# A change to a kernel

A Trainium2 kernel in raw Bass. Each change is traced through the code before it is run; then its result is given, and at the end why.

## The inputs

From the reference program:

~~~python
D_MODEL = 1024
BATCH = 1
SEQ = 256
DEPTH = 2
GRID_W = 64
CTX_LEN = 256
N_MIXERS = 2
N_A = (DEPTH + 1) // 2
N_B = DEPTH // 2
D_MIX = D_MODEL
CHUNK = 128
CM_GROUPS = 8
CM_GROUP_DIM = D_MIX // CM_GROUPS
SSM_GROUP = 16
SSM_GROUPS = D_MIX // SSM_GROUP
SSM_STATE = 64
PEER_HEADS = 8
PEER_KEYS = 128
PEER_EXPERTS = PEER_KEYS * PEER_KEYS
PEER_TOPK = 16
PEER_DKEY = 512
PEER_DHALF = PEER_DKEY // 2
PEER_BLOCK = 128
N_MOD = 6
EPS = 1e-6
CHUNK_2 = 64
QBLOCK = 128
N_A_2 = DEPTH // 2
N_B_2 = DEPTH - N_A_2
FOX_HEADS = 16
FOX_HEAD_DIM = 64
FOX_WIDTH = FOX_HEADS * FOX_HEAD_DIM
MLA_HEADS = 16
MLA_NOPE = 128
MLA_ROPE = 64
MLA_V = 128
KV_LORA = 256
Q_LORA = 768
ROPE_THETA = 10000.0
D_FF = 2816
CONV_W = 3
_drawn_inputs = setup_inputs
def setup_inputs(seed=0):
    out = dict(first_inputs(seed))
    for name, value in second_inputs(seed + 1).items():
        if name != "x":
            out[name + "_2"] = value
    return out
def setup_inputs(seed=0):
    import zlib
    import numpy as np
    out = dict(_drawn_inputs(seed))
    spreads = {}
    factors = {'ctx': 8.0,
     'c_ctx': 8.0,
     'ada_b': 2.832,
     'norm1_g': 7.885,
     'norm2_g': 8.0,
     'final_g': 2.759,
     'cm_ln_g': 8.0,
     'cm_ln_b': 8.0,
     'cm_b_s': 8.0,
     'ssm_lam_re': 8.0,
     'ssm_lam_im': 3.269,
     'ssm_log_step': 4.484,
     'ssm_b_re': 4.671,
     'ssm_b_im': 4.797,
     'ssm_c_re': 4.796,
     'ssm_c_im': 4.724,
     'peer_w_q': 3.276,
     'peer_keys': 3.295,
     'peer_u': 3.658,
     'peer_v': 3.252,
     'fox_norm_2': 8.0,
     'kv_in_norm_2': 8.0,
     'kv_norm_2': 8.0,
     'mla_norm_2': 8.0,
     'q_norm_2': 8.0,
     'ffn_norm_2': 4.926,
     'ffn_conv_b_2': 8.0,
     'final_norm_2': 2.839}
    for name, (base, spread) in spreads.items():
        noise = np.random.default_rng([zlib.crc32(name.encode()), seed]).standard_normal(out[name].shape)
        drawn = base * np.exp(spread * noise) if base else spread * noise
        out[name] = __import__('jax').numpy.asarray(drawn.astype(out[name].dtype))
    for name, factor in factors.items():
        out[name] = (out[name] * factor).astype(out[name].dtype)
    return out
~~~

## The kernel

This version passes the check below. Parts that the changes do not touch are left out, as marked.

~~~python
import math
from contextlib import ExitStack
import numpy as np
import concourse.bass as bass
from concourse import mybir
ALU = mybir.AluOpType
ACT = mybir.ActivationFunctionType
F32 = mybir.dt.float32
U32 = mybir.dt.uint32
F22 = mybir.dt.float32r
HIGH = 0xFFFFF000
AX_X = mybir.AxisListType.X
ds = bass.ds
P = 128
D = 1024
KT = D // P
SEQ = 256
TOK = 2 * SEQ
# ... lines 19 to 21 left out
GRID_W = 64
BLK = 2048
COLS = BLK // KT
SLOTS = 4
HEADS, KEYS, TOPK, DHALF = 8, 128, 16, 256
EXPERTS = KEYS * KEYS
RING = 8
# ... lines 29 to 50 left out
    def __init__(self, sem, credit=0):
        self.sem, self.total, self.credit = sem, credit, credit
# ... lines 53 to 56 left out
class Chain:
    def __init__(self, sem):
        self.sem, self.n, self.it, self.per = sem, 0, None, 0
    def link(self, eng, ins):
        self.n += 1
        ins.then_inc(self.sem, 1)
        eng.wait_ge(self.sem, self.n if self.it is None else self.it * self.per + self.n)
    def enter(self, it, per):
        self.it, self.per, self.start = it, per, self.n
    def leave(self, rounds):
        assert self.n - self.start == self.per, (self.n - self.start, self.per)
        self.n = self.start + self.per * rounds
        self.it = None
# ... lines 70 to 72 left out
def program(nc, t):
    with ExitStack() as ctx:
# ... lines 75 to 86 left out
        HT = sb("HT", [P, KT, TOK])
# ... lines 88 to 90 left out
        with nc.sbuf_tensor("AR", [P, 30208], F32) as whole_arena:
# ... lines 92 to 94 left out
        XP = sb("XP", [P, 2, KT, SEQ], F22)
        GVP = sb("GVP", [P, 2, 2, SEQ], F22)
        PARTS_END = 6144 + 6 * BLK + 2 * KT * SEQ + 4 * SEQ
        PS = ctx.enter_context(nc.psum_tensor("PS", [P, 8, 512], F32))
# ... lines 99 to 107 left out
        def view(off, *dims):
            n = int(np.prod(dims))
            assert off + n <= 30208
            ap = AR[:, off:off + n]
            if len(dims) == 2:
                return ap.rearrange("p (a b) -> p a b", a=dims[0])
            if len(dims) == 3:
                return ap.rearrange("p (a b c) -> p a b c", a=dims[0], b=dims[1])
            if len(dims) == 4:
                return ap.rearrange("p (a b c d) -> p a b c d", a=dims[0], b=dims[1], c=dims[2])
            return ap
# ... lines 119 to 122 left out
        IOTA = CON[:, C_IOTA:C_IOTA + TOPK]
# ... lines 124 to 128 left out
        w_used = [sem(f"w_used{s}") for s in range(SLOTS)]
# ... lines 130 to 143 left out
        pool = Chain(sem("pool_chain"))
# ... lines 145 to 150 left out
        def load(slot, n, src, cols=BLK):
            sp.wait_ge(w_used[slot], n + 1)
# ... lines 153 to 155 left out
        def apart(eng):
            eng.sem_inc(parted, 1)
        def row(ap):
            return ap.partition_broadcast(P)
        def setup():
            in_sem, cs_done = sem("inputs_in"), sem("silu_done")
            CV = SM[:, 24:24 + 2 * KT].rearrange("p (k c) -> p k c", c=2)
            CS = SM[:, 44:44 + 2 * KT].rearrange("p (k c) -> p k c", c=2)
            xr = x_ready.plan(1)
            def sync():
                for one, n in [(one, 1) for one in w_used] + primed_sems:
                    sp.sem_inc(one, n)
                for signal in (sums_taken, u_used, v_used, y_taken, q_saved, s_saved):
# ... lines 169 to 196 left out
        def norm(src, tbs, gain=None, mod=None, dst=None, width=D, junk=None, out_ht=True, ht_off=0, grow=None, keep=False):
# ... lines 198 to 215 left out
            def act_():
# ... lines 217 to 229 left out
                for i, tb in enumerate(tbs):
                    for q in range(halves):
                        m = min(4, kt - 4 * q)
                        a.wait_ge(n_turned.sem, tu + i * halves + q + 1)
                        a.copy(HT[:, 4 * q:4 * q + m, ht_off + i * P:ht_off + (i + 1) * P],
                               PS[:, 4 + (i * halves + q) % 4, 0:m * P].rearrange("p (k t) -> p k t", k=m)).then_inc(n_ht.sem, 1)
            def dve_():
# ... lines 237 to 240 left out
                if mod:
                    for shift, scale in dict.fromkeys(mod):
                        sc = AR[:, scale:scale + D]
                        dve.link(v, v.scalar_tensor_tensor(sc, sc, 1.0, grow, ALU.add, ALU.mult))
                for i, tb in enumerate(tbs):
                    if not keep:
                        v.wait_ge(n_std.sem, sd + i + 1)
                        dve.link(v, v.reciprocal(RSTD[:, i:i + 1], STD[:, i:i + 1]))
                    mul = AR[:, mod[i][1]:mod[i][1] + D] if mod else grow
                    one = v.scalar_tensor_tensor(dst(tb), src(tb), RSTD[:, i:i + 1], mul, ALU.mult, ALU.mult)
                    if mod:
                        dve.link(v, one)
                        one = v.tensor_tensor(dst(tb), dst(tb), AR[:, mod[i][0]:mod[i][0] + D], ALU.add)
                    one.then_inc(n_h.sem, 1)
            def pe_():
                if not out_ht:
                    return
                for i, tb in enumerate(tbs):
                    pe.wait_ge(n_h.sem, hh + i + 1)
                    for q in range(halves):
# ... lines 261 to 263 left out
                        elif ht:
# ... lines 265 to 274 left out
        def turn(src, tbs, kt, ready, ready_at, dst):
# ... lines 276 to 288 left out
            def act_():
                for i, tb in enumerate(tbs):
                    for q in range(halves):
                        b = i * halves + q
                        a.wait_ge(n_turned.sem, tu + b + 1)
                        a.copy(dst(q, i), PS[:, 4 + b % 4, :].rearrange("p (k t) -> p k t", k=4)).then_inc(n_ht.sem, 1)
            return pe_, act_, ht + n * halves
        def linear(w, nblk, ntb, lhs, evac, unroll=4, ht_at=None, kt=KT):
            uw = take([nblk // unroll if s < unroll else 0 for s in range(SLOTS)])
            st = sums_taken.plan(nblk * ntb)
# ... lines 299 to 306 left out
            def pe_():
# ... lines 308 to 310 left out
                with pe.Fori(0, rounds) as r:
                    for s in range(unroll):
                        pe.wait_ge(w_full[s], (r + uw[s] + 1) * 16)
                        pe.wait_ge(sums_taken.sem, r * (unroll * ntb) + (st + (s - 1) * ntb))
                        for tb in range(ntb):
# ... lines 316 to 318 left out
                        mm.then_inc(w_used[s], 1)
            def take_round(eng, r):
                for s in range(unroll):
                    eng.wait_ge(w_used[s], r + uw[s] + 2)
                    for tb in range(ntb):
                        evac(r * unroll + s, tb, bank(s, tb)).then_inc(sums_taken.sem, 1)
            def take_sums(eng, chain=None, per=0, only=None):
# ... lines 326 to 328 left out
                with eng.Fori(0, rounds) as r:
                    if chain:
                        chain.enter(r, per)
                    take_round(eng, r)
                if chain:
                    chain.leave(rounds)
            return sync, pe_, take_sums, st + nblk * ntb
        def add_gated(gate_of, ntb, tmp, cols=COLS):
            def evac(blk, tb, sums):
# ... lines 338 to 341 left out
                dve.link(v, v.tensor_tensor(half, sums, AR[:, ds(blk * cols + gate_of(tb), cols)], ALU.mult))
# ... lines 343 to 351 left out
        def chunk_mixer(ht_at):
            Z = view(12288, 4, 2 * D)
            WS = view(20480, KT, P)
            BS = view(21504, KT)
# ... lines 356 to 369 left out
            turn_pe, turn_act, turn_end = turn(lambda tb: Z[:, tb, D:2 * D], range(4), KT, mixed, lambda i: 8 * (i + 1),
# ... lines 371 to 399 left out
            def dve_():
# ... lines 401 to 408 left out
                for tb in range(4):
                    zv = Z[:, tb, 0:D]
                    v.wait_ge(std_done, tb + 1)
                    dve.link(v, v.reciprocal(RV[:, tb:tb + 1], STDV[:, tb:tb + 1]))
                    dve.link(v, v.tensor_scalar(zv, zv, NMEAN[:, tb:tb + 1], RV[:, tb:tb + 1], ALU.add, ALU.mult))
                    dve.link(v, v.tensor_tensor(zv, zv, LNG, ALU.mult))
                    v.tensor_tensor(zv, zv, LNB, ALU.add).then_inc(v_done, 1)
                v.wait_ge(sums_taken.sem, in_end)
                for tb in range(4):
                    v.wait_ge(mix_done, tb + 1)
                    for h in range(KT):
# ... lines 420 to 424 left out
            def pe_():
                in_pe()
                pe.wait_ge(par_in, li + 64)
                for tb in range(4):
# ... lines 429 to 431 left out
                    for h in range(KT):
# ... lines 433 to 439 left out
        u_full = [sem(f"u_full{s}") for s in range(RING)]
        v_full = [sem(f"v_full{s}") for s in range(RING)]
        u_used, v_used = Signal(sem("u_used"), RING), Signal(sem("v_used"), RING)
        keys_in, q_saved = Signal(sem("keys_in")), Signal(sem("q_saved"), 2)
        q_sums = Signal(sem("q_sums"))
        s_sums, s_saved = Signal(sem("s_sums")), Signal(sem("s_saved"), 2)
        ids_ready, top_shift, exp_done = Signal(sem("ids_ready")), Signal(sem("top_shift")), Signal(sem("exp_done"))
# ... lines 447 to 449 left out
        def peer(layer, ntb, ht_at):
            T = ntb * P
            UB = view(12288, RING, D)
            VB = [view(i * D, D) for i in range(4)] + [view((6 + i) * D, D) for i in range(4)]
            KEY = view(20480, HEADS, 4, KEYS)
            QT = view(24576, 4, TOK)
# ... lines 456 to 458 left out
            OH = view(28416, 2, TOPK, TOPK)
            DIAG = view(4 * D, 4, P)
            YG = view(10 * D, D)
            at = 64
            TV, IXF, TAB, K12 = (SM[:, at + 32 * i:at + 32 * (i + 1)].rearrange("p (h k) -> p h k", h=2) for i in range(4))
            TI = SM[:, 192:224].bitcast(U32).rearrange("p (h k) -> p h k", h=2)
            TABU = SM[:, 224:256].bitcast(U32).rearrange("p (h k) -> p h k", h=2)
            TS, EX = view(28928, 4, TOPK), view(28992, 4, TOPK)
            TC = SM[:, 272:288].bitcast(U32)
            NTOP, SUM = view(29056, 4), view(29060, 4)
            RSUM = SM[:, 306:307]
            EX2 = view(4 * D + 640, TOPK)
            ACTV = SM[:, 308:372].rearrange("p (t k) -> p t k", t=4)
            GELU = SM[:, 372:436].rearrange("p (t k) -> p t k", t=4)
            GATE = SM[:, 436:500].rearrange("p (t k) -> p t k", t=4)
            WGT = GELU
            IDS = view(4 * D + 512, 4, TOPK).bitcast(U32)
            IDP = view(4 * D + 576, 4, TOPK).bitcast(U32)
            n = HEADS * ntb
            rows_n = n * TOPK
            per_slot = ntb * TOPK // RING
            rb = ring_use[0]
            ring_use[0] += HEADS * per_slot
            uw = take([HEADS, HEADS, 0, 0])
            uu, vu = u_used.plan(rows_n), v_used.plan(rows_n)
            ki = keys_in.plan(16)
            q_first, qs_first = q_sums.plan(HEADS * 2 + 4), q_saved.plan(HEADS * 4 + 4)
            qm, qs = q_first + 4, qs_first + 4
            HALF = T // 2
            sm_, sv = s_sums.plan(n), s_saved.plan(n)
            ir, tsh, ed = ids_ready.plan(n), top_shift.plan(n), exp_done.plan(n)
            gd, wr, dr = gelu_done.plan(n), w_ready.plan(n), diag_ready.plan(rows_n)
            yt = y_taken.plan(n)
            hh = n_h.total
            st = sums_taken.total
            xr = x_ready.plan(1)
            H_ROWS = ntb * TOPK
            def sync():
                sp.wait_ge(n_h.sem, hh)
                sp.dma_start(KEY, t["peer_keys"][layer].rearrange("p h a b k -> p h (a b) k")).then_inc(keys_in.sem, 16)
# ... lines 499 to 504 stand in the diff
                        pe.wait_ge(w_full[j // 2], (h + uw[j // 2] + 1) * 16)
                    pe.wait_ge(q_saved.sem, h * 4 + (qs + j - 1))
# ... lines 507 to 515 stand in the diff
                        if part == 0 and j % 2 == 0:
                            pe.wait_ge(w_full[j // 2], (uw[j // 2] + 1) * 16)
                        pe.wait_ge(q_saved.sem, qs_first + part * 4 + j - 1)
                        for k in range(KT):
                            mm = pe.matmul(PS[:, j % 2, 0:HALF], W[:, j // 2, k * COLS + (j % 2) * P:k * COLS + (j % 2 + 1) * P],
                                           HT[:, k, part * HALF:(part + 1) * HALF], start=(k == 0), stop=(k == KT - 1))
                        mm.then_inc(w_used[j // 2] if part and j % 2 else q_sums.sem, 1)
                    pe.wait_ge(q_saved.sem, qs_first + part * 4 + 4)
                    key_scores(0, range(part * ntb // 2, (part + 1) * ntb // 2))
            def key_scores(h, tbs):
                for tb in tbs:
                    pe.wait_ge(s_saved.sem, h * ntb + (sv + tb - 1))
                    for half in range(2):
                        for c in range(2):
                            mm = pe.matmul(PS[:, 2 + tb % 2, half * KEYS:(half + 1) * KEYS],
                                           QT[:, half * 2 + c, tb * P:(tb + 1) * P],
# ... lines 532 to 540 stand in the diff
                        i = tb * TOPK + k
                        pe.wait_ge(diag_ready.sem, h * H_ROWS + (dr + i + 1))
                        pe.wait_ge(v_full[i % RING], (h * per_slot + (rb + i // RING + 1)) * 16)
                        for c in range(2):
# ... lines 545 to 566 stand in the diff
                        if part and j % 2:
                            a.wait_ge(w_used[j // 2], uw[j // 2] + 2)
                        else:
                            a.wait_ge(q_sums.sem, q_first + (4 + j // 2 if part else j) + 1)
                        a.copy(QT[:, j, part * HALF:(part + 1) * HALF], PS[:, j % 2, 0:HALF]).then_inc(q_saved.sem, 1)
                    save_scores(0, range(part * ntb // 2, (part + 1) * ntb // 2))
# ... lines 573 to 603 stand in the diff
                for j in range(m):
                    last = v.max(vals[j][:, 0:8], src[j])
                dve.link(v, last)
                apart(v)
                for j in range(m):
                    v.max_index(ix[j][:, 0:8], vals[j][:, 0:8], src[j])
                    last = v.match_replace(scratch[j], vals[j][:, 0:8], src[j], NEG)
                dve.link(v, last)
                apart(v)
                for j in range(m):
                    last = v.max(vals[j][:, 8:16], scratch[j])
                dve.link(v, last)
                apart(v)
                for j in range(m):
                    last = v.max_index(ix[j][:, 8:16], vals[j][:, 8:16], scratch[j])
                dve.link(v, last)
            def choose(h, tb):
                v.wait_ge(s_saved.sem, h * ntb + (sv + tb + 1))
# ... lines 622 to 624 left out
                dve.link(v, v.tensor_tensor(CAND.rearrange("p (a b) -> p a b", a=TOPK),
                                            TV[:, 0, :].unsqueeze(2).to_broadcast([P, TOPK, TOPK]),
                                            TV[:, 1, :].unsqueeze(1).to_broadcast([P, TOPK, TOPK]), ALU.add))
# ... lines 628 to 630 left out
                dve.link(v, v.tensor_scalar(TABU[:, 1, :], TC, 15, None, ALU.bitwise_and))
                dve.link(v, v.tensor_copy(TAB, TABU))
                flat = OH.rearrange("p h k j -> p (h k) j")
                dve.link(v, v.tensor_tensor(flat, TAB.rearrange("p h k -> p (h k)").unsqueeze(2).to_broadcast([P, 2 * TOPK, TOPK]),
                                            IOTA.unsqueeze(1).to_broadcast([P, 2 * TOPK, TOPK]), ALU.is_equal))
                dve.link(v, v.tensor_tensor(OH, OH, IXF.unsqueeze(2).to_broadcast([P, 2, TOPK, TOPK]), ALU.mult))
                dve.link(v, v.tensor_reduce(K12.rearrange("p h k -> p (h k)"), flat, AX_X, ALU.add))
                dve.link(v, v.scalar_tensor_tensor(EX2, K12[:, 0, :], float(KEYS), K12[:, 1, :], ALU.mult, ALU.add))
                v.tensor_scalar(IDS[:, tb, :], EX2, float(layer * EXPERTS), None, ALU.add).then_inc(ids_ready.sem, 1)
            def gates(h, tb):
                v.wait_ge(exp_done.sem, h * ntb + (ed + tb + 1))
                dve.link(v, v.reciprocal(RSUM, SUM[:, tb:tb + 1]))
                dve.link(v, v.tensor_scalar(GATE[:, tb, :], EX[:, tb, :], RSUM, None, ALU.mult))
            def add_rows(m):
                h, tb = m
                v.wait_ge(v_used.sem, h * H_ROWS + (vu + (tb + 1) * TOPK))
                gate = MODX[5] if tb < 2 else MODC[5]
                sums = PS[:, 4 + (tb % 2) * 2:6 + (tb % 2) * 2, :].rearrange("p a b -> p (a b)")
                dve.link(v, v.tensor_tensor(YG, sums, gate, ALU.mult))
                v.tensor_tensor(XA[:, tb, :], XA[:, tb, :], YG, ALU.add).then_inc(y_taken.sem, 1)
            def dve_head(h, more, before=True):
                for tb in range(ntb):
                    for k in range(TOPK):
                        i = tb * TOPK + k
                        v.wait_ge(u_full[i % RING], (h * per_slot + (rb + i // RING + 1)) * 16)
                        v.tensor_tensor_reduce(UB[:, i % RING, :], UB[:, i % RING, :], H[:, tb, :], 1.0, 0.0,
                                               ALU.mult, ALU.add, ACTV[:, tb, k:k + 1]).then_inc(u_used.sem, 1)
                    if tb:
                        add_rows((h, tb - 1))
                    elif before:
                        add_rows((h - 1, ntb - 1))
                        gates(h, ntb - 1)
                    v.wait_ge(gelu_done.sem, h * ntb + (gd + tb + 1))
                    v.tensor_tensor(WGT[:, tb, :], GELU[:, tb, :], GATE[:, tb, :], ALU.mult).then_inc(w_ready.sem, 1)
                    if more:
                        if tb:
                            gates(h + 1, tb - 1)
                        choose(h + 1, tb)
            LINKS = 15
            def dve_():
                v.wait_ge(n_h.sem, hh)
                for tb in range(ntb):
                    choose(0, tb)
                    gates(0, tb)
                dve_head(0, True, before=False)
                with v.Fori(1, HEADS - 1) as h:
                    dve.enter(h - 1, ntb * (LINKS + 2 + 1))
                    dve_head(h, True)
                    dve.leave(HEADS - 2)
                dve_head(HEADS - 1, False)
# ... lines 681 to 709 stand in the diff
        A8S = SM[:, 192:320].rearrange("p (r g) -> p r g", r=2)
        mats_stored = Signal(sem("mats_stored"))
        def front(cs_done, CS, load_x):
            at = [N_MOD * DEPTH * D]
            def new(*dims):
                ap = view(at[0], *dims)
                at[0] += int(np.prod(dims))
                return ap
            small = [0]
            HF = HT[:, :, :].rearrange("p k t -> p (k t)")
            def tiny(*dims):
                n = int(np.prod(dims))
                ap = HF[:, small[0]:small[0] + n]
                small[0] += n
                return ap.rearrange("p (a b) -> p a b", a=dims[0]) if len(dims) == 2 else ap.rearrange("p (a b c) -> p a b c", a=dims[0], b=dims[1])
            G_ = GROUPS
            LR, LI, LOGS, STEP, E, MAG, TH, K, RED, SN, CS_, A_R, A_I, DEN, X1, X2, CO_R, CO_I = (tiny(1, G_) for _ in range(18))
            BR, BI, CR, CI, BBR, BBI = (new(G_, GDIM) for _ in range(6))
            T1, T2 = new(G_, GDIM), new(G_, GDIM)
            PR, PI = new(T8 + 1, G_), new(T8 + 1, G_)
            INR, INI, OUTR, OUTI = (new(T8, G_) for _ in range(4))
# ... lines 731 to 796 left out
            def act_():
# ... lines 798 to 805 left out
                with a.Fori(0, NCH) as c:
                    a.wait_ge(ev_added, 1 + c)
                    for j in range(PER):
                        s, n = slot_use(c, j)
                        a.wait_ge(w_used[s], n + 2)
                        a.copy(EV[:, j * COLS:(j + 1) * COLS], PS[0:2, 6 + j % 2, 0:COLS]).then_inc(ev_saved, 1)
                    a.wait_ge(mt_sums, 1 + c + 1)
                    a.wait_ge(mt_out, 1 + c * 16)
                    a.copy(MT.rearrange("p (b g) x -> p b (g x)", b=4), PS[:, 0:4, :]).then_inc(mt_saved, 1)
                    a.wait_ge(k_sums, 1 + c + 1)
                    a.wait_ge(k_out, 1 + c * N_K)
                    a.copy(KS, PS[:, 4, 0:2 * P].rearrange("p (g d x) -> p g d x", g=CG, d=2)).then_inc(k_saved, 1)
# ... lines 818 to 826 left out
            def dve_():
                L = lambda ins: dve.link(v, ins)
# ... lines 829 to 900 left out
                with v.Fori(0, NCH) as c:
                    dve.enter(c, 9)
# ... lines 903 to 924 left out
                    dve.leave(NCH)
            def pe_():
                pe.wait_ge(cs_done, 1)
                with pe.Fori(0, NCH) as c:
                    for j in range(PER):
# ... lines 930 to 932 left out
                        for k in range(KT):
                            mm = pe.matmul(PS[0:2, 6 + j % 2, 0:COLS], CS[:, k, :], W[:, s, k * COLS:(k + 1) * COLS],
                                           start=(k == 0), stop=(k == KT - 1))
                        mm.then_inc(w_used[s], 1)
# ... lines 937 to 950 left out
        def ssm(ht_at):
# ... lines 952 to 984 left out
            def to_h(blk, tb, sums):
                return a.copy(H[:, tb, ds(blk * COLS, COLS)], sums)
            in_sync, in_pe, in_take, in_end = linear(t["ssm_w_in"], 4, 4, lambda k, tb: HT[:, k, tb * P:(tb + 1) * P], to_h, ht_at=ht_at)
            turn_pe, turn_act, turn_end = turn(lambda tb: VAL[:, tb, :], range(2), KT, z_done, lambda i: i + 1,
# ... lines 989 to 994 left out
            def lag_rows(eng, c, u, d, dst, full):
                for s in range(T8):
                    at = d * LAGS + s * GDIM
                    eng.dma_start(dst[u][s * GDIM:(s + 1) * GDIM], lag_scr[:, ds(c * CG, CG), at:at + P]).then_inc(full[u], 16)
            def pool_():
                g.wait_ge(v_sums, 2 + NCH)
                with g.Fori(0, ROUNDS) as r:
                    for u in range(2):
                        g.wait_ge(y_sums, r * 2 + (1 + u))
                        apart(g)
# ... lines 1005 to 1043 left out
            def pe_():
                in_pe()
                def turn_inputs(c, u):
                    pe.wait_ge(uc_cut, c + 1)
                    pe.wait_ge(ut_saved, 1 + c)
                    apart(pe)
# ... lines 1050 to 1062 left out
                def state_round(r, more):
                    for u in range(2):
                        states(r * 2 + u, r, u)
                        if more or u == 0:
# ... lines 1067 to 1087 left out
                with pe.Fori(0, NW // 4) as r:
                    for s in range(4):
                        pe.wait_ge(w_full[s], (r + uw[s] + 1) * 16)
                        pe.wait_ge(sums_taken.sem, r * 8 + (st + (s // 2 - 1) * 4))
                        for tb in range(2):
                            for k in range(KT):
                                mm = pe.matmul(PS[:, s, tb * COLS:(tb + 1) * COLS], HT[:, k, tb * P:(tb + 1) * P],
                                               W[:, s, k * COLS:(k + 1) * COLS], start=(k == 0), stop=(k == KT - 1))
                        mm.then_inc(w_used[s], 1)
            def act_():
                in_take(a)
                def cut_inputs(c, r, u):
                    a.wait_ge(uc_in[u], r * 16 + 16)
                    a.wait_ge(ut_sums, 1 + c)
                    a.copy(UCG[u].rearrange("k g (s c) -> k g s c", s=T8), UC[u].rearrange("k s (g c) -> k g s c", g=CG)).then_inc(uc_cut, 1)
                def save_round(r, more):
                    for u in range(2):
# ... lines 1105 to 1108 left out
                        a.copy(UTST[u], PS[:, 4 + 3 * u, :].rearrange("p (g k) -> p g k", g=CG)).then_inc(ut_saved, 1)
                        if u == 0:
                            cut_inputs(c + 1, r, 1)
                        elif more:
                            cut_inputs(c + 1, r + 1, 0)
                        a.wait_ge(v_sums, 2 + c + 1)
                        for x in range(2):
                            ins = a.copy(V[0:64, :, x, ds(c * CG, CG)].rearrange("p k g -> p g k"), parts(u)[0:64, :, x, :])
# ... lines 1117 to 1122 left out
                with a.Fori(1, NBLK - 1) as j:
                    for h in range(2):
                        a.wait_ge(whole[h], j + 1)
                    a.copy(V[:, ds(j, 1)].rearrange("p a r g -> p (a r) g"), STATE_).then_inc(placed, 1)
                a.wait_ge(placed, NBLK - 1)
                def cut_states(c, u):
                    a.wait_ge(y_sums, 1 + c)
                    a.copy(UTLS[u], UTL[:, ds(c * CG, CG), :]).then_inc(hst_done, 1)
# ... lines 1131 to 1133 left out
                    a.copy(HST[u][0:64], fwd).then_inc(hst_done, 1)
                    a.copy(HST[u][64:P][:, :, :, ::-1], bwd).then_inc(hst_done, 1)
                def save_y(c, r, u):
                    a.wait_ge(y_sums, 2 + c + 1)
                    a.wait_ge(y_out[u], 1 + r * 16)
                    a.copy(YC[u].rearrange("k t (g x) -> k g t x", g=CG)[:, :, ::-1, :],
# ... lines 1140 to 1152 left out
                with a.Fori(0, NW // 4) as r:
                    for s in (1, 3):
                        a.wait_ge(w_used[s], r + uw[s] + 2)
                        a.wait_ge(sums_taken.sem, r * 8 + (st + (s // 2) * 4))
                        a.activation(SG, PS[:, s, :].rearrange("p (t c) -> p t c", t=2), ACT.Sigmoid).then_inc(sg_done, 1)
            def dve_():
# ... lines 1159 to 1198 left out
                for tb in range(2):
                    dve.link(v, v.tensor_tensor(H[:, tb, :], H[:, tb, :], DROW, ALU.mult))
                    v.tensor_tensor(Y[:, tb, :], Y[:, tb, :], H[:, tb, :], ALU.add).then_inc(y_done, 1)
                with v.Fori(0, NW // 4) as r:
                    dve.enter(r, 8)
                    for s in (1, 3):
                        v.wait_ge(sg_done, r * 2 + (s // 2 + 1))
                        v.wait_ge(w_used[s - 1], r + uw[s - 1] + 2)
                        for tb in range(2):
# ... lines 1208 to 1210 left out
                            dve.link(v, v.tensor_tensor(x, PS[:, s - 1, tb * COLS:(tb + 1) * COLS], SG[:, tb, :], ALU.mult))
                            dve.link(v, v.tensor_tensor(x, x, AR[:, ds(col + 2 * D, COLS)], ALU.mult))
                            v.tensor_tensor(dst, dst, x, ALU.add).then_inc(sums_taken.sem, 2)
                    dve.leave(NW // 4)
# ... lines 1215 to 1221 left out
        def fox(ht_at):
# ... lines 1223 to 1229 left out
            FW = view(8192, KT, FOX_H)
# ... lines 1231 to 1241 left out
            turn_pe, turn_act, turn_end = turn(lambda tb: O[:, tb, :], range(2), KT, o_taken, lambda i: 1 + 4 * PAIRS,
# ... lines 1243 to 1258 left out
            def pe_():
                def project(r, s):
# ... lines 1261 to 1263 left out
                    for part in range(2):
                        for k in range(KT):
                            mm = pe.matmul(PS[:, s, part * SEQ:(part + 1) * SEQ], W[:, s, k * COLS + part * P:k * COLS + (part + 1) * P],
                                           HT[:, k, 0:SEQ], start=(k == 0), stop=(k == KT - 1))
                    mm.then_inc(w_used[s], 1)
                    if s == 0:
                        pe.wait_ge(w_full[2], (r + uw[2] + 1) * 16)
                        pe.wait_ge(v_saved, r)
                        for tb in range(2):
                            for k in range(KT):
                                mm = pe.matmul(PS[:, 2, tb * COLS:(tb + 1) * COLS], HT[:, k, tb * P:(tb + 1) * P],
                                               W[:, 2, k * COLS:(k + 1) * COLS], start=(k == 0), stop=(k == KT - 1))
                        mm.then_inc(w_used[2], 1)
                def scores(r, s):
# ... lines 1278 to 1307 left out
                def pe_round(r, more):
                    for s in range(2):
                        scores(r, s)
                        if s == 0:
                            project(r, 1)
                        elif more:
# ... lines 1314 to 1318 left out
                for tb in range(2):
                    for k in range(KT):
                        mm = pe.matmul(PS[:, 7, tb * FOX_H:(tb + 1) * FOX_H], HT[:, k, tb * P:(tb + 1) * P], FW[:, k, :],
                                       start=(k == 0), stop=(k == KT - 1))
# ... lines 1323 to 1329 left out
            def act_():
                def save(r, s):
                    a.wait_ge(w_used[s], r + uw[s] + 2)
                    a.activation(QP[:, s, :], PS[:, s, 0:SEQ], ACT.Copy, scale=FOX_D ** -0.5).then_inc(qk_saved, 1)
                    a.copy(KP[:, s, :], PS[:, s, SEQ:2 * SEQ]).then_inc(qk_saved, 1)
                    if s == 0:
                        a.wait_ge(w_used[2], r + uw[2] + 2)
                        a.copy(VT[:, :, ds(r * COLS, COLS)], PS[:, 2, :].rearrange("p (t c) -> p t c", t=2)).then_inc(v_saved, 1)
# ... lines 1338 to 1346 left out
                def save_turned(r, s):
                    j = r * 2 + s
                    for i in range(2):
                        a.wait_ge(pt_sums, 1 + j * 2 + (i + 1))
                        a.copy(PTB[:, i, :], PS[:, 5 + i, 0:SCORES]).then_inc(pt_saved, 1)
                def act_round(r, more):
                    for s in range(2):
# ... lines 1354 to 1356 left out
                        elif more:
# ... lines 1358 to 1368 left out
            def dve_():
# ... lines 1370 to 1375 left out
                def pair(j, more):
# ... lines 1377 to 1435 left out
        def ffn(layer, ht_at):
# ... lines 1437 to 1455 left out
            def sync():
                sp.wait_ge(x_ready.sem, xr)
                sp.dma_start(CW, t["ffn_conv"][layer]).then_inc(cw_in, 16)
                def fetch(s, c, first=False):
                    if first:
                        load(s, uw[s], t[names[s]][c])
                    else:
                        sp.wait_ge(split_done, split_at(s, c - 1))
                        sp.dma_start(W[:, s, :], wblock(t[names[s]], c)).then_inc(w_full[s], 16)
# ... lines 1465 to 1478 left out
            def pe_():
                def project(c):
                    for s in range(2):
# ... lines 1482 to 1488 left out
                        mm.then_inc(w_used[s], 1)
                def output(c, start, stop):
# ... lines 1491 to 1499 left out
                    mm.then_inc(w_used[2], 1)
# ... lines 1501 to 1509 left out
            def act_():
                def save_high(s, c):
                    a.wait_ge(masked, split_at(s, c))
                    a.copy(WP[:, s, 0, :], WT).then_inc(high_done, 1)
                def chunk(c, more):
                    a.wait_ge(cw_ready, c0 + c + 1)
                    a.wait_ge(conv_done, 1 + c0 + c)
                    for s in range(2):
                        a.wait_ge(w_used[s], c + uw[s] + 2)
                        for m in range(2):
                            i = s * 2 + m
                            src = PS[:, 4 + s, m * SEQ:(m + 1) * SEQ]
                            a.copy(U[:, i, 2:SEQ + 2], src).then_inc(u_saved, 1)
# ... lines 1523 to 1537 left out
            def dve_():
# ... lines 1539 to 1543 left out
                def split_block(s, c):
                    v.wait_ge(w_full[s], (c + uw[s] + 1) * 16)
                    v.wait_ge(w_used[s], c + (uw[s] + 1))
# ... lines 1547 to 1578 left out
                v.wait_ge(w_used[2], uw[2] + FFC + 1)
# ... lines 1580 to 1589 left out
        def rope(dst, src, t1, t2, done):
# ... lines 1591 to 1596 left out
            return v.tensor_tensor(dst[:, 1, :], t1[:, 1, :], t2[:, 1, :], ALU.add).then_inc(done, 1)
        def mla_down(ht_at):
# ... lines 1599 to 1607 left out
            def pe_():
                pe.wait_ge(n_ht.sem, ht_at)
                pe.wait_ge(sums_taken.sem, st)
                for b in range(n_blk):
# ... lines 1612 to 1621 left out
                    mm.then_inc(w_used[s], 1)
            def act_():
                for b in range(n_blk):
                    s = b % SLOTS
                    a.wait_ge(w_used[s], uw[s] + b // SLOTS + 2)
                    sums = PS[:, b, :].rearrange("p (t c) -> p t c", t=2)
                    dst = H[:, 0:2, b * COLS:(b + 1) * COLS] if b < n_blk - 2 else H[:, 2:4, 0:KVL] if b == n_blk - 2 else RAW
                    a.copy(dst, sums).then_inc(saved, 1)
# ... lines 1630 to 1634 left out
        def mla(ht_at):
# ... lines 1636 to 1663 left out
            def pe_():
                def project(r):
                    for u in range(UNITS):
# ... lines 1667 to 1671 left out
                        if u < 3:
# ... lines 1673 to 1676 left out
                            mm.then_inc(w_used[s], 1)
# ... lines 1678 to 1684 left out
                        else:
# ... lines 1686 to 1689 left out
                            mm.then_inc(p_sums if tb == 0 else w_used[s], 1)
                def scores(r):
# ... lines 1692 to 1726 left out
            def act_():
                def save(r):
                    for u in range(UNITS):
                        if u < 3:
                            a.wait_ge(w_used[u], r + (uw[u] + 2))
                        elif u < 6:
                            a.wait_ge(p_sums, r * 3 + (u - 2))
                        else:
                            a.wait_ge(w_used[3], r + (uw[3] + 2))
# ... lines 1736 to 1755 left out
                def save_turned(r):
                    for i in range(G4):
                        a.wait_ge(pt_sums, BY_HEAD + 1 + r * G4 + (i + 1))
                        a.copy(PTB[:, i, :], PS[:, i, 0:SCORES]).then_inc(pt_saved, 1)
# ... lines 1760 to 1854 left out
        def _(eng):
# ... lines 1856 to 1859 left out
        def _(eng):
# ... lines 1861 to 1864 left out
        def _(eng):
# ... lines 1866 to 1869 left out
        def _(eng):
# ... lines 1871 to 1874 left out
        def _(eng):
# ... lines 1876 to 1885 left out
def constants():
    rows = np.repeat(np.arange(SEQ // GRID_W, dtype=np.float32), GRID_W)
# ... lines 1888 to 1964 left out
~~~

## The check

Each version is built for the chip and then run in the instruction-level simulator with its race detector on. The run must end, and the outputs must be finite and agree with the reference within bounds. A version can fail by a data race, a semaphore race, a deadlock, NaN or inf, wrong values, a read of memory that it has not written, or a refusal by the build. The simulator fills memory that was never written with NaN and refuses most reads of bytes that still belong to an earlier tile.

## Change 1, to the kernel above

~~~diff
--- before.py
+++ after.py
@@ -499,6 +499,11 @@
                 with sp.Fori(0, HEADS) as h:
                     for s in range(2):
                         load(s, h + uw[s], wblock(t[f"peer_w_q{layer}"], h * 2 + s))
+            SPREAD = H_ROWS - 8
+            def projected(rows):
+                return min(4 * KT, -(-rows * 4 * KT // SPREAD))
+            def saved_at(j):
+                return next(i for i in range(H_ROWS) if projected(i + 1) >= (j + 1) * KT) + 5
             def queries(h):
                 for j in range(4):
                     if j % 2 == 0:
@@ -507,9 +512,9 @@
                     for k in range(KT):
                         mm = pe.matmul(PS[:, j % 2, 0:T], W[:, j // 2, k * COLS + (j % 2) * P:k * COLS + (j % 2 + 1) * P],
                                        HT[:, k, 0:T], start=(k == 0), stop=(k == KT - 1))
-                    mm.then_inc(w_used[j // 2] if j % 2 else q_sums.sem, 1)
-                pe.wait_ge(q_saved.sem, h * 4 + (qs + 4))
-                key_scores(h, range(ntb))
+                        if k == KT - 1:
+                            mm.then_inc(w_used[j // 2] if j % 2 else q_sums.sem, 1)
+                        yield
             def first_queries():
                 for part in range(2):
                     for j in range(4):
@@ -532,9 +537,12 @@
                                            KEY[:, ds(h, 1), half * 2 + c, :].rearrange("p a k -> p (a k)"),
                                            start=(c == 0), stop=(c == 1))
                     mm.then_inc(s_sums.sem, 1)
-            def pe_head(h, more):
-                if more:
-                    queries(h + 1)
+            def pe_head(h, scores, ahead):
+                if scores:
+                    pe.wait_ge(q_saved.sem, (h + 1) * 4 + (qs + 4))
+                    key_scores(h + 1, range(ntb))
+                left = queries(h + 2) if ahead else iter(())
+                done = 0
                 for tb in range(ntb):
                     pe.wait_ge(y_taken.sem, h * ntb + (yt + tb - 1))
                     for k in range(TOPK):
@@ -545,22 +553,27 @@
                             mm = pe.matmul(PS[:, 4 + (tb % 2) * 2 + c, :], DIAG[:, k % 4, :], VB[i % RING][:, c * 512:(c + 1) * 512],
                                            start=(k == 0), stop=(k == TOPK - 1))
                         mm.then_inc(v_used.sem, 1)
+                        while done < projected(i + 1):
+                            next(left, None)
+                            done += 1
+                next(left, None)
             def pe_():
                 pe.wait_ge(n_ht.sem, ht_at)
                 pe.wait_ge(sums_taken.sem, st)
                 pe.wait_ge(keys_in.sem, ki + 16)
                 first_queries()
-                with pe.Fori(0, HEADS - 1) as h:
-                    pe_head(h, True)
-                pe_head(HEADS - 1, False)
-            def save_queries(h):
-                for j in range(4):
-                    if j % 2:
-                        a.wait_ge(w_used[j // 2], h + (uw[j // 2] + 2))
-                    else:
-                        a.wait_ge(q_sums.sem, h * 2 + (qm + j // 2 + 1))
-                    a.copy(QT[:, j, 0:T], PS[:, j % 2, 0:T]).then_inc(q_saved.sem, 1)
-                save_scores(h, range(ntb))
+                for _ in queries(1):
+                    pass
+                with pe.Fori(0, HEADS - 2) as h:
+                    pe_head(h, True, True)
+                pe_head(HEADS - 2, True, False)
+                pe_head(HEADS - 1, False, False)
+            def save_query(h, j):
+                if j % 2:
+                    a.wait_ge(w_used[j // 2], h + (uw[j // 2] + 2))
+                else:
+                    a.wait_ge(q_sums.sem, h * 2 + (qm + j // 2 + 1))
+                a.copy(QT[:, j, 0:T], PS[:, j % 2, 0:T]).then_inc(q_saved.sem, 1)
             def save_first_queries():
                 for part in range(2):
                     for j in range(4):
@@ -573,31 +586,37 @@
             def save_scores(h, tbs):
                 for tb in tbs:
                     a.wait_ge(s_sums.sem, h * ntb + (sm_ + tb + 1))
-                    a.wait_ge(ids_ready.sem, h * ntb + (ir + tb + 1 - ntb) if not isinstance(h, int) else ir)
+                    a.wait_ge(ids_ready.sem, ir if isinstance(h, int) and h == 0 else h * ntb + (ir + tb + 1 - ntb))
                     a.copy(S[:, tb], PS[:, 2 + tb % 2, 0:2 * KEYS].rearrange("p (h k) -> p h k", h=2)).then_inc(s_saved.sem, 1)
             def exps(h, tb):
                 a.wait_ge(top_shift.sem, h * ntb + (tsh + tb + 1))
                 a.activation(EX[:, tb, :], TS[:, tb, :], ACT.Exp, bias=NTOP[:, tb:tb + 1], accum_out=SUM[:, tb:tb + 1]).then_inc(exp_done.sem, 1)
-            def act_head(h, more):
-                if more:
-                    save_queries(h + 1)
+            def act_head(h, scores, ahead):
+                if scores:
+                    save_scores(h + 1, range(ntb))
                 for tb in range(ntb):
                     a.wait_ge(u_used.sem, h * H_ROWS + (uu + (tb + 1) * TOPK))
                     a.activation(GELU[:, tb, :], ACTV[:, tb, :], ACT.Gelu_apprx_tanh).then_inc(gelu_done.sem, 1)
                     a.wait_ge(w_ready.sem, h * ntb + (wr + tb + 1))
                     for k in range(TOPK):
+                        for j in range(4):
+                            if ahead and saved_at(j) == tb * TOPK + k:
+                                save_query(h + 2, j)
                         a.wait_ge(v_used.sem, h * H_ROWS + (vu + tb * TOPK + k - 3))
                         a.mul(DIAG[:, k % 4, :], IDENT, WGT[:, tb, k:k + 1]).then_inc(diag_ready.sem, 1)
-                    if more:
+                    if scores:
                         exps(h + 1, tb)
             def act_():
                 a.wait_ge(n_h.sem, hh)
                 save_first_queries()
+                for j in range(4):
+                    save_query(1, j)
                 for tb in range(ntb):
                     exps(0, tb)
-                with a.Fori(0, HEADS - 1) as h:
-                    act_head(h, True)
-                act_head(HEADS - 1, False)
+                with a.Fori(0, HEADS - 2) as h:
+                    act_head(h, True, True)
+                act_head(HEADS - 2, True, False)
+                act_head(HEADS - 1, False, False)
             def best16(vals, ix, src, scratch):
                 m = len(src)
                 apart(v)
@@ -681,29 +700,39 @@
                 add_rows((HEADS - 1, ntb - 1))
                 v.wait_ge(y_taken.sem, yt + n)
                 v.memset(SM[:, 500:501], 0.0).then_inc(x_ready.sem, 1)
-            def pool_head(h):
-                def fetch(tb, k, table, ring, full, used):
-                    i = tb * TOPK + k
-                    g.wait_ge(used[0].sem, h * H_ROWS + (used[1] + i + 1 - RING))
-                    apart(g)
-                    g.indirect_dma_start(out=ring[i % RING], out_offset=None, in_=table,
-                                         in_offset=bass.IndirectOffsetOnAxis(ap=IDP[:, tb, k:k + 1], axis=0)).then_inc(full[i % RING], 16)
-                ub = [UB[:, i, :] for i in range(RING)]
-                for tb in range(ntb + 1):
-                    if tb < ntb:
-                        g.wait_ge(ids_ready.sem, h * ntb + (ir + tb + 1))
-                        apart(g)
-                        pool.link(g, g.tensor_copy(IDP[:, tb, :], IDS[:, tb, :]))
-                    for k in range(TOPK):
-                        if tb < ntb:
-                            fetch(tb, k, t["peer_u"], ub, u_full, (u_used, uu))
-                        if tb:
-                            fetch(tb - 1, k, t["peer_v"], VB, v_full, (v_used, vu))
+            ub = [UB[:, i, :] for i in range(RING)]
+            def fetch(h, i, table, ring, full, used):
+                tb, k = divmod(i, TOPK)
+                g.wait_ge(used[0].sem, h * H_ROWS + (used[1] + i + 1 - RING))
+                apart(g)
+                g.indirect_dma_start(out=ring[i % RING], out_offset=None, in_=table,
+                                     in_offset=bass.IndirectOffsetOnAxis(ap=IDP[:, tb, k:k + 1], axis=0)).then_inc(full[i % RING], 16)
+            def take_ids(h, tb):
+                g.wait_ge(ids_ready.sem, h * ntb + (ir + tb + 1))
+                apart(g)
+                pool.link(g, g.tensor_copy(IDP[:, tb, :], IDS[:, tb, :]))
+            def fetch_u(h, i):
+                fetch(h, i, t["peer_u"], ub, u_full, (u_used, uu))
+            def fetch_v(h, i):
+                fetch(h, i, t["peer_v"], VB, v_full, (v_used, vu))
+            def pool_block(h, tb, before):
+                take_ids(h, tb)
+                for k in range(TOPK):
+                    fetch_u(h, tb * TOPK + k)
+                    if tb:
+                        fetch_v(h, (tb - 1) * TOPK + k)
+                    elif before:
+                        fetch_v(h - 1, (ntb - 1) * TOPK + k)
             def pool_():
-                with g.Fori(0, HEADS) as h:
-                    pool.enter(h, ntb)
-                    pool_head(h)
-                    pool.leave(HEADS)
+                for tb in range(ntb):
+                    pool_block(0, tb, False)
+                with g.Fori(1, HEADS) as h:
+                    pool.enter(h - 1, ntb)
+                    for tb in range(ntb):
+                        pool_block(h, tb, True)
+                    pool.leave(HEADS - 1)
+                for k in range(TOPK):
+                    fetch_v(HEADS - 1, (ntb - 1) * TOPK + k)
             return Stage(sync=sync, pe=pe_, act=act_, dve=dve_, pool=pool_)
         NCH = GROUPS // CG
         A8R = SM[:, 64:192].rearrange("p (r g) -> p r g", r=2)
~~~

### Trace

1. The diff in order.
- `SPREAD`, `projected`, `saved_at`: Python tables only.
- `queries` becomes a generator that yields per matmul (banks 0 and 1, `w_full`, `w_used`, `q_sums`). Its trailing `q_saved` wait and `key_scores` call go.
- `pe_head`: scores of h+1 first, then DIAG matmuls (banks 4 to 7) mixed with queries of h+2.
- `pe_`: `queries(1)` before the loop, six looped heads, two static ones.
- `save_queries` becomes `save_query`, writing QT. `save_scores` gets a new `ids_ready` test.
- `act_head` and `act_`: query saves placed among the DIAG rows.
- Pool: last v block of h-1 mixed with the first u block of h. `IDP` is rewritten earlier and the chain has a prologue.

2. Query semaphore bases. The first queries make 8 saves and 6 `q_sums` increments (four in part 0; j=0 and j=2 in part 1). `qs = qs_first + 4`, so head 0 ends at qs+4. `queries(1)`, j=0 waits for 4+qs-1, which is 7 of 8 saves, so the last bank 0 copy is done. j=1 waits for qs+4, all 8. Head 1 ends at qs+8, and `pe_head(0)` waits for `(h + 1) * 4 + (qs + 4)` = qs+8. `save_query(1,0)` waits for qm+2+1 = q_first+7, the seventh increment. The values agree.

3. Can QT be overwritten while key scores read it? `save_query(h+2,0)` waits for a `q_sums` increment on a matmul issued after `key_scores(h+1)`. The Trainium skill's TensorE page says matmuls start and complete in program order, so that increment implies the reads finished. For head 1 the order is `first_queries`, with key scores of head 0, then `queries(1)`. Closed.

4. Can the interleave deadlock? With ntb=4, H_ROWS=64 and SPREAD=56. `projected` reaches 8, 16, 24, 32 at rows i=12, 26, 40, 54, giving `saved_at` 17, 31, 45, 59. j=2 starts at PE row 28 and needs save 0, which ACT issues at row 17, before diag 28. j=3 starts at row 42 and needs save 1, at ACT row 31. ACT at row 59 needs query 3, finished behind PE row 54; the DIAG wait there already needs row 55. No cycle.

5. With ntb=2, H_ROWS=32 and SPREAD=24. The thresholds fall at rows 5, 11, 17, 23, so saves are at 10, 16, 22, 28, all below 32. j=2 starts at PE row 12 and needs the save at ACT row 10. j=3 starts at row 18 and needs the save at row 16. All 32 yields fit; the final `next(left, None)` only ends the generator. An empty iterator is harmless for the static heads.

6. Weights. Queries of h+2 need `w_full` at h+2+uw+1. `load` waits for `w_used` at h+2+uw+1, reached when queries of h+1 finished, one head earlier. The loop emits h+2 up to 7, matching eight loads per slot. There is no wait on something later.

7. PSUM groups. Query groups stay open in bank 0 or 1 while row groups run in banks 4 to 7. The skill's PSUM page clears written bits only in the bank of the `first_mm` output, so neither group disturbs the other. Score banks 2 and 3 are finished before queries resume. ACT copies bank j%2 while PE may write only the other bank; the j+2 matmul waits for that save. Closed.

8. Scores. `save_scores(h+1)` waits for `ids_ready` at (h+1)*ntb+ir+tb+1-ntb, the choice of head h, so S is free. For h+1=7 the value is a Python int, and the new test `h == 0` still uses the real count. `choose(h+1,tb)` gets its scores at the start of ACT head h, as needed.

9. Pool progress. Block (h,0) takes ids from `choose(h,0)`, made in DVE head h-1, tb=0. `fetch_u(h,8)` needs DVE row 0 of head h. DVE gets there after `choose(h,ntb-1)`, which follows the last WGT and gates of the previous tb. For ntb=4 that last exp needs v rows up to 43, fetched in block 3. None needs the delayed v rows 48 to 63. `add_rows(h-1,3)` comes after sixteen u rows of head h, all fetchable, while the v rows are fed between them. No cycle.

10. Rings and counts. For v of head h-1 the wait is (h-1)*H_ROWS+vu+i+1-8: slot i%8 is free once row i-8 is used. The per-slot v order is unchanged, so `v_full` targets hold. The last sixteen v fetches follow the loop. The pool chain has ntb links outside, then `enter(h - 1, ntb)` from start=n, then `leave(HEADS - 1)`: 8*ntb links in total, with every target matching.

11. Is `IDS` safe? `choose(h+1,tb)` writes it after all u rows of (h,tb) were used, and those rows were fetched after `take_ids(h,tb)`. Closed.

12. Is `IDP` overwritten under gathers in flight? For ntb=4, `take_ids(h,0)` follows `fetch_v(h-1,47)`, which waited for rows 0 to 39, so readers of tb=0 are complete. For ntb=2 it follows `fetch_v(h-1,15)`, which waited only for rows 0 to 7. Gathers 8 to 15 may be unfinished, and `ids_ready(h,0)` does not cover them. This is a real suspicion.

13. The old body had the same relation elsewhere. With ntb=2, `fetch_v(h-1,31)` waited for rows 0 to 23. Then sixteen u fetches waited on `u_used` up to row 7, and `take_ids(h,1)` rewrote `IDP[:,1]`. DVE row 7 of head h precedes `add_rows(h-1,1)`, so gathers 24 to 31 were equally uncompleted. The skill's DMA page has descriptors generated on the Pool cores, which puts the offset read with the issuing instruction rather than the later data movement. The skill does not state the offset read's exact moment. The ntb calls are left out; if only 4 occurs, step 12 already closes it.

14. Remaining neighbours. GELU, ACTV, GATE and DIAG keep their waits: diag of row i still waits for row i-4. EX and TS for h+1 are still made at the end of each tb. HT is read until head 5 only, before `x_ready`. No operand changes engine or memory, and no space is added.

15. The forecast is that the schedule holds in both sizes. The riskiest new access is the earlier `IDP` rewrite in `take_ids(h, 0)`. For ntb=4 it is closed by `used[1] + i + 1 - RING`; for ntb=2 it rests on the Pool issue order, on which the previous body also relied. A race there is the remaining doubt.

Verdict before the run: it passes the check (chance of passing: 86 in 100).

### Result

The version failed with a data race.

~~~text
RaceCondition: Single-core race (core 0)
WRITE(AR) without proper synchronization with prior op READ(AR) that updates v_full0 to 1056, but this WRITE only waited on v_full0 >= 1040.
Prior Instruction I-13973 :  PL DMACopy out=[dt.float32@AR_set:[[30208, 128], [1, 1024]]] in=[dt.float32@in_peer_v_set:[[1024, 32768], [1, 1024]], dt.uint32@AR_set+4680:[[30208, 128], [1, 1]], R[Pool_last_index_13971]] queue=qPoolDynamic mode=Copy oob_is_err=True cce_op=AluOpType.bypass single_packet=False ant_dge_precooked=False  update:S[v_full0]+=16
Current Instruction I-14055 :  PL TensorCopy out=[dt.uint32@AR_set+4672:[[30208, 128], [1, 16]]] in=[dt.uint32@AR_set+4608:[[30208, 128], [1, 16]]]  update:S[pool_chain]++1
~~~

## Trying a fix

Step 12: `v_full0` 1056 is v row 8 of head 0 with ntb=2, reading offset 4680, `IDP[:, 0, 8]`; 1040, row 0, was all that `take_ids(1, 0)` waited on before writing 4672. `take_ids(h, 1)` overtakes rows 24 to 31 likewise. Both need a `v_used` wait.

~~~diff
--- before.py
+++ after.py
@@ -717,4 +717,6 @@
                 fetch(h, i, t["peer_v"], VB, v_full, (v_used, vu))
             def pool_block(h, tb, before):
+                if before:
+                    g.wait_ge(v_used.sem, (h - 1) * H_ROWS + (vu + (tb + 1) * TOPK))
                 take_ids(h, tb)
                 for k in range(TOPK):
~~~

The wait has the count that `add_rows` uses for a block, so every v gather reading `IDP[:, tb]` has finished before the copy. Those gathers were issued earlier, and their DIAG rows need only ids of head h-1 and scores already under way, so no cycle appears. With ntb=4 the count is already implied by the ring waits. No link or space total changes. The remaining risk is another fault later in the ntb=2 call. Chance of passing: 88 in 100.

The patched version passed the check.

The run confirms that the `v_used` wait cures the reported fault; the patched version was not run on a chip. The wait in front of `take_ids(h, 1)` was not tested alone. With ntb=2 both waits ask for more than the rule does: Pool holds the next block until the matmuls have used the previous head's rows of that block, though landed gathers would do. Naming head 0 and ntb=2 rests on left-out calls.

## Why change 1 failed

The message's rule decides: an offset read stays open until an observed completion closes it. Before the change, with ntb=2, the copy that is now `take_ids(h, 0)` followed the v fetch of row 31 of head h-1, which waited for rows 0 to 23, so every tb=0 read was complete.

Harm on a chip is unclear: the Trainium skill's GPSIMD page makes no barrier of Pool instruction order, but when a gather reads its offsets is not established here.

The trace in hindsight. Step 12 found the exact pair: "Gathers 8 to 15 may be unfinished". Step 13 dismissed it with "The old body had the same relation elsewhere", and step 15 rested on "Pool issue order, on which the previous body also relied".

The relation was not the same for either tile. The old tb=1 rewrite followed a wait on `u_used` for row 7 of head h, whose gather was issued after v rows 24 to 31. Within one ring a later packet's write comes after an earlier packet's read; nothing is ordered across engines. Both kinds of gather go out through `fetch` on Pool, where by the skill's DMA page all 16 engines post each gather's +1 and it lands only after that engine's earlier writes, the earlier v gathers' own +1 among them, so the landed u rows showed that the earlier offset reads were over. Step 13 looked only for the v gathers' own completion and missed this.

In the failing version's order with ntb=2, the last u wait before `take_ids(h, 0)` is for row 23, whose gather precedes v row 8. Before `take_ids(h, 1)` it is for row 7, whose gather precedes v row 24. Neither closes the reads that are left, so the patched version waits on `v_used` at both.

Step 13 also assumed that the offset read ends at issue.

To carry over. When a gather and a rewrite of its offset tile come closer together in issue order, work out for each block count which completions the rewrite has observed, and whether these, with the order inside a ring, close every earlier read of that tile. Do not take over the answer found for a neighbouring tile.
